# A change to a kernel

A Trainium2 kernel in raw Bass. Each change is traced through the code before it is run; then its result is given, and at the end why.

## The inputs

From the reference program:

~~~python
D_MODEL = 1024
BATCH = 1
SEQ = 256
DEPTH = 2
HEAD_DIM = 64
N_HEADS = 4
BRANCH_WIDTH = N_HEADS * HEAD_DIM
N_BRANCHES = 4
Q_BLOCK = 128
RMS_EPS = 1e-6
DSW_PATTERNS = ((128, 1), (512, 4), (2048, 16))
MLA_Q_RANK = 192
MLA_KV_RANK = 128
MLA_NOPE_DIM = 64
MLA_ROPE_DIM = 32
MLA_V_DIM = 64
ROPE_THETA = 10000.0
NSA_CMP_BLOCK = 32
NSA_CMP_STRIDE = 16
NSA_CMP_HIDDEN = 128
NSA_SEL_BLOCK = 64
NSA_TOP_N = 16
NSA_WINDOW = 512
NSA_KV_DIM = 64
NSA_FORCE_SCORE = 1e9
N_ALIBI_HEADS = 8
D_IN = sum(w for _, w in IN_SPLITS)
N_MIXERS = 2
N_ATTN_LAYERS = (DEPTH + 1) // 2
N_RWKV_LAYERS = DEPTH // 2
DA_HEADS = 8
DA_HEAD_DIM = D_MODEL // (2 * DA_HEADS)
DA_QBLOCK = 128
RMS_EPS_2 = 1e-5
RW_HEAD = 64
RW_HEADS = D_MODEL // RW_HEAD
RW_DECAY_LORA = max(32, int(round(1.8 * D_MODEL ** 0.5 / 32)) * 32)
RW_AAA_LORA = max(32, int(round(1.8 * D_MODEL ** 0.5 / 32)) * 32)
RW_MV_LORA = max(32, int(round(1.3 * D_MODEL ** 0.5 / 32)) * 32)
RW_GN_EPS = 64e-5
MOE_GROUPS = 4
def setup_inputs(seed=0):
    out = dict(first_inputs(seed))
    for name, value in second_inputs(seed + 1).items():
        if name != "x":
            out[name + "_2"] = value
    return out
def setup_inputs(seed=0):
    import zlib
    import numpy as np
    out = dict(_drawn_inputs(seed))
    spreads = {}
    factors = {'mla_q_norm': 7.563,
     'mla_kv_norm': 4.418,
     'nsa_b1': 8.0,
     'nsa_b2': 6.786,
     'b_merge': 8.0,
     'attn_subln_g_2': 6.259,
     'rw_w1_2': 8.0,
     'rw_w2_2': 8.0,
     'rw_a0_2': 5.66,
     'rw_k_k_2': 8.0,
     'rw_k_a_2': 7.034,
     'rw_lnx_g_2': 22.492,
     'rw_lnx_b_2': 24.318,
     'moe_rg_b_2': 8.0,
     'moe_re_b_2': 8.0}
    for name, (base, spread) in spreads.items():
        noise = np.random.default_rng([zlib.crc32(name.encode()), seed]).standard_normal(out[name].shape)
        drawn = base * np.exp(spread * noise) if base else spread * noise
        out[name] = __import__('jax').numpy.asarray(drawn.astype(out[name].dtype))
    for name, factor in factors.items():
        out[name] = (out[name] * factor).astype(out[name].dtype)
    return out
~~~

## The kernel

This version passes the check below. Parts that the changes do not touch are left out, as marked.

~~~python
import math
from contextlib import ExitStack
import numpy as np
import concourse.bass as bass
from concourse import mybir
F = mybir.dt.float32
ALU = mybir.AluOpType
ACT = mybir.ActivationFunctionType
AX = mybir.AxisListType.X
ADD, SUB, MUL, MAX, MIN = ALU.add, ALU.subtract, ALU.mult, ALU.max, ALU.min
P = 128
S = 256
D = 1024
NT = 2
KT = 8
L1 = 2
RING = 4
MORE = 4
# ... lines 19 to 36 left out
        for tt in range(NT):
# ... lines 38 to 40 left out
    per_tile("bc", np.stack([np.where(dist >= 0, -sl_c[h] * dist, NEG) for h in HORD]))
# ... lines 42 to 47 left out
    for tt in range(NT):
# ... lines 49 to 117 left out
        self.tiles, self.of = tiles, {}
        self.restart()
    def restart(self):
        self.next, self.free, self.held = 0, [()] * len(self.tiles), set()
# ... lines 122 to 127 left out
        old, self.free[i] = self.free[i], free
        self.of[name] = i
        return self.tiles[i], old
    def last(self, name):
        self.of[name] = len(self.tiles) - 1
# ... lines 133 to 135 left out
class Chunks:
    def __init__(self, sems):
        self.sems, self.at = sems, {}
    def landed(self, name):
        k, _, count = self.at.get(name, (0, None, 16))
        return self.sems[k], count
# ... lines 142 to 145 left out
def bc(ap, shape):
    return ap.to_broadcast(shape)
# ... lines 148 to 157 left out
def wcols(ap, kt, w):
    return ap[:, 0:kt * w].rearrange("p (k n) -> p k n", k=kt)
def memory(nc, T, out, ctx):
    m = Memory()
    tabs = tables()
    def sb(name, w, parts=P):
# ... lines 164 to 167 left out
    m.dve, m.act, m.pool, m.pe = Done(sem("dve_done")), Done(sem("act_done")), Done(sem("pool_done")), Done(sem("pe_done"))
    m.engines = (m.dve, m.act, m.pool, m.pe)
    m.ps = Slots([ctx.enter_context(nc.psum_tensor(f"ps{i}", [P, 1024], F))[:, :] for i in range(4)])
# ... lines 171 to 176 left out
    m.hb = sb("hb", 2 * D).rearrange("p (t d) -> p t d", t=NT)
    m.hT = sb("hT", 2 * D).rearrange("p (k s) -> p k s", k=KT)
# ... lines 179 to 182 left out
    def carve(w):
        a = arena[:, at[0]:at[0] + w]
        at[0] += w
        assert at[0] <= 21900, at[0]
        return a
# ... lines 188 to 196 left out
    m.idn = tab["idn"]
# ... lines 198 to 202 left out
    def vcol(name, k=0, parts=slice(0, P)):
        return m.vec[parts, VO[name] + k:VO[name] + k + 1]
    def rrow(name, w, off=0):
        return m.row[:, RO[name] + off:RO[name] + off + w]
    def sml(name, w):
        if name not in m.small_at:
            if m.small_next + w > 256:
                m.small_next = 0
            m.small_at[name] = m.small_next
            m.small_next += w
        o = m.small_at[name]
        return m.small[:, o:o + w]
    m.vcol, m.rrow, m.sml, m.VO = vcol, rrow, sml, VO
# ... lines 216 to 226 left out
    f.qT, f.kT = (carve(512).rearrange("p (j s) -> p j s", j=2) for _ in range(2))
    f.v = carve(512).rearrange("p (t n) -> p t n", t=NT)
    f.tmp = carve(1024)
# ... lines 230 to 234 left out
    f.sgates = [a.rearrange("p a b -> p (a b)") for a in (m.mT, m.hb, m.lnr)] + [arena[:, b0:b0 + 2048]]
# ... lines 236 to 241 left out
    f.qk, f.rp = (carve(512).rearrange("p (u n) -> p u n", u=16) for _ in range(2))
# ... lines 243 to 252 left out
    d = m.diff = Memory()
    d.qT, d.kT = (carve(2048).rearrange("p (h s) -> p h s", h=8) for _ in range(2))
    d.v, d.o = (carve(2048).rearrange("p (t n) -> p t n", t=NT) for _ in range(2))
# ... lines 256 to 262 stand in the diff
    e.gates, e.sel, e.pos = (carve(64).rearrange("p (t n) -> p t n", t=NT) for _ in range(3))
    e.flag, e.flag2 = (carve(16).bitcast(mybir.dt.int32) for _ in range(2))
    e.pad = carve(1)
# ... lines 266 to 271 left out
    e.hid = [m.hb[:, a, :] for a in range(2)]
    e.x2 = m.hb[:, 0, 0:512].rearrange("p (k e n) -> p k e n", k=KT, e=2)
    e.gu2, e.yb2 = m.hb[:, 0, 512:1024], m.hb[:, 1, 0:512]
    e.hs2, e.sg2 = (m.hb[:, 1, 512 + 256 * i:768 + 256 * i].rearrange("p (k a n) -> p k a n", k=4, a=2) for i in range(2))
# ... lines 276 to 289 left out
    r.rT, r.kT, r.kk, r.aT, r.Lc = (big() for _ in range(5))
# ... lines 291 to 302 left out
    r.S = [None, r.st.rearrange("p k n -> p (k n)"), tab["cz1"][:, 0:512], tab["cz1"][:, 512:1024]]
    return m
def tensor_program(t, m):
    pe, act, dve, pool = m.pe, m.act, m.dve, m.pool
    tab, idn, hT, x = m.tab, m.idn, m.hT, m.x
    ps = m.ps
    ps.restart()
    def mm(lst, name=None):
        for n, (o, l, r, first, last) in enumerate(lst):
            i = t.matmul(o, l, r, start=first, stop=last, skip_group_check=True)
            if n == len(lst) - 1:
                i.then_inc(*pe.one(name))
# ... lines 315 to 319 left out
    def tr(lst, name=None):
        for n, (o, a, e) in enumerate(lst):
            i = t.transpose(o, a, e)
            if n == len(lst) - 1:
                i.then_inc(*pe.one(name))
    def tile(name, *free):
        p, old = ps.take(name, *free)
        for engine, done in old:
            t.wait_ge(*engine(done))
        return p
    def proj_T(w, rhs, nk, outs):
        return [(o, w[:, k, c], rhs[:, k, :], k == 0, k == nk - 1) for o, c in outs for k in range(nk)]
    def proj_tok(lhs, w, nk, o, c):
        return [(o[i], lhs[:, k, i * P:(i + 1) * P], w[:, k, c], k == 0, k == nk - 1) for i in range(NT) for k in range(nk)]
# ... lines 334 to 362 left out
    def first_layer(l):
        f, L = m.first, f"l{l} "
        qT, kT, v, gates = f.qT, f.kT, f.v, []
# ... lines 366 to 368 left out
        def tok_major(name, wn, w, kw, c0, *free):
            p = tile(L + name, *free)
            o = p.rearrange("p (t n) -> p t n", t=NT)
            t.wait_ge(*m.w.landed(L + wn))
            mm(proj_tok(hT, wcols(m.w(L + wn), KT, kw), KT, [o[:, i, 0:w] for i in range(NT)], slice(c0, c0 + w)), L + name)
        def heads_T(name, wn, kw, c0, n, *free):
            p = tile(L + name, *free)
            t.wait_ge(*m.w.landed(L + wn))
            mm(proj_T(wcols(m.w(L + wn), KT, kw), hT, KT,
                      [(p[:, i * 256:(i + 1) * 256], slice(c0 + i * P, c0 + (i + 1) * P)) for i in range(2 * n)]), L + name)
        def fill(n=2):
            for _ in range(n):
# ... lines 381 to 385 left out
                t.wait_ge(*m.w.landed(wn))
                mm(proj_T(w, hT, KT, [(p[:, n_ * 256:(n_ + 1) * 256], slice((2 * (g % 2) + n_) * P, (2 * (g % 2) + n_ + 1) * P))
                                      for n_ in range(2)]), name)
        def score_qk(q, k):
            def go(p, i):
                SL = P * (i + 1)
                return [(p[:, hh * 512 + j * SL:hh * 512 + (j + 1) * SL], q[64 * hh:64 * hh + 64, j, i * P:(i + 1) * P],
                         k(hh, j)[:, 0:SL], True, True) for j in range(2) for hh in range(2)]
# ... lines 394 to 399 left out
        def merge(b):
            wn = L + f"branch{b}"
            w = wcols(m.w(wn), 2, D)
            for half in range(2):
                name = L + f"merge{b}{half}"
                p = tile(name, (dve, name + " out"))
                t.wait_ge(*m.w.landed(wn))
# ... lines 407 to 414 left out
        lst = proj_tok(hT, wcols(m.w(L + "in1"), KT, 512), KT, [o[:, i, :] for i in range(NT)], slice(0, 512))
        t.wait_ge(*m.w.landed(L + "in1"))
# ... lines 417 to 436 left out
        t.wait_ge(*dve(L + "b cq normed"))
# ... lines 438 to 443 left out
        lst = []
# ... lines 445 to 455 left out
        lst = []
# ... lines 457 to 480 left out
        t.wait_ge(*m.w.landed(L + "in4"))
        lst = [(p[:, 0:256], wv[:, k, 0:128], hT[:, k, :], k == 0, k == 7) for k in range(KT)]
# ... lines 483 to 490 left out
        lst = []
# ... lines 492 to 504 left out
        t.wait_ge(*m.w.landed(L + "nsa1"))
# ... lines 506 to 518 left out
        lst = [(p[64 * hh:64 * hh + 64, 0:32], m.w2n[l][:, 0, :], f.hid[:, 0, :], True, True) for hh in range(2)]
# ... lines 520 to 544 left out
        for s in range(2):
            w = S - s * P
            p = tile(L + f"d z{s}", (dve, L + f"d z{s}"))
            t.wait_ge(*act(L + "d kT"))
# ... lines 549 to 557 left out
        sp, lst = f.sp, []
# ... lines 559 to 569 left out
        lst = []
        for i in range(NT):
            for u, h in enumerate(HORD):
# ... lines 573 to 583 left out
        for i in range(NT):
            p = tile(L + f"out{i}", (dve, L + f"x{i}"))
            ws = [wcols(m.w(L + f"wout{half}"), KT, 512) for half in range(2)]
            for half in range(2):
                t.wait_ge(*m.w.landed(L + f"wout{half}"))
            for part in range(2):
                t.wait_ge(*dve(L + f"merged{part}"))
                lst = [(p[:, 512 * half:512 * half + 512], m.mT[:, k, i * P:(i + 1) * P], ws[half][:, k, :], k == 0, k == KT - 1)
                       for half in range(2) for k in range(4 * part, 4 * part + 4)]
                mm(lst, L + f"out{i}" if part else None)
    def final_norm(i):
# ... lines 595 to 613 stand in the diff
            t.wait_ge(*dve(f"{n} ln{i}"))
            tr([(p[:, k * P:(k + 1) * P], x[:, i, k * P:(k + 1) * P], idn) for k in range(KT)], name)
            p = tile(f"moe{l} route{i}", (dve, f"moe{l} logits{i}"))
            t.wait_ge(*act(name + " out a"))
            t.wait_ge(*dve(name + " out b"))
            mm([(p[:, 0:36], hT[:, k, i * P:(i + 1) * P], m.rw36[:, l, k, :], k == 0, k == KT - 1) for k in range(KT)], f"moe{l} route{i}")
# ... lines 620 to 646 stand in the diff
                 d.kT[64 * cc:64 * cc + 64, 2 * g + hl, 0:SL], True, True) for hl in range(2) for cc in range(2)], n)
        def back(g, i):
            n = f"da{g}{i} "
            a = (d.Sb, d.S2)[g % 2][i][:, 0:2 * P * (i + 1)]
            p = tile(n + "tr", (act, n + "pt"))
            t.wait_ge(*dve(n + "a"))
            tr([(p[:, c * P:(c + 1) * P], a[:, c * P:(c + 1) * P], idn) for c in range(2 * (i + 1))], n + "tr")
            p = tile(n + "pv", (act, n + "o"))
            t.wait_ge(*act(n + "pt"))
            lst = []
            for hl in range(2):
                for s in range(i + 1):
# ... lines 659 to 689 stand in the diff
        p = ps.last(M + "count")
        for i in range(NT):
            t.wait_ge(*dve(M + f"sel{i}"))
# ... lines 693 to 697 left out
        psum = ps.tiles
# ... lines 699 to 702 left out
        def gates_T(buf, name):
            tr([(buf[:, (2 * q + i) * P:(2 * q + i + 1) * P], e.og[q][:, i * P:(i + 1) * P], idn)
# ... lines 705 to 711 left out
        for half in range(2):
# ... lines 713 to 715 left out
        for pr in range(E // 2):
# ... lines 717 to 723 left out
            with t.If(many != 0):
                most = t.value_load(e.flag2[0:1, pr:pr + 1], min_val=0, max_val=1)
                with t.If(most != 0):
                    t.wait_ge(*dve(N + "all in"))
                    t.wait_ge(*act(N + "all in"))
                    for w in wg:
                        t.wait_ge(*m.w.landed(w))
# ... lines 731 to 741 left out
                    for w in wd:
                        t.wait_ge(*m.w.landed(w))
# ... lines 744 to 759 left out
                with t.Else():
# ... lines 761 to 772 left out
                    for q in range(4):
                        t.wait_ge(*m.w.landed(wg[q]))
# ... lines 775 to 782 left out
                    for q in range(2):
                        t.wait_ge(*m.w.landed(wd[q]))
# ... lines 785 to 796 left out
            with t.Else():
# ... lines 798 to 807 left out
                for q in range(4):
                    t.wait_ge(*m.w.landed(wg[q]))
# ... lines 810 to 817 left out
                for q in range(2):
                    t.wait_ge(*m.w.landed(wd[q]))
# ... lines 820 to 832 left out
        ps.free = [((dve, M + "experts"), (act, M + "experts"))] * 4
# ... lines 834 to 836 left out
    def rwkv():
        r = m.rw
        B = blocks(m)
        for half, n in enumerate(("rw in0", "rw in1")):
# ... lines 841 to 843 left out
        def proj(name, ready, src):
            for half in range(2):
                n = f"rw {name}{half}"
                p = tile(n, (act, n))
                t.wait_ge(*m.w.landed(n))
# ... lines 849 to 855 left out
        t.wait_ge(*m.w.landed("rw lora1"))
# ... lines 857 to 860 left out
        for base, n_ in ((0, "lw"), (64, "aT")):
            for half in range(2):
# ... lines 863 to 865 left out
                t.wait_ge(*m.w.landed("rw lora2"))
# ... lines 867 to 876 left out
        lst = [(p[:, 0:256], lv[:, k, 128:256], r.xb[:, k, :], k == 0, k == 7) for k in range(KT)]
        lst += [(p[0:32, 256:512], lv[:, k, 256:288], r.xb[:, k, :], k == 0, k == 7) for k in range(KT)]
        mm(lst, "rw g")
        ln = r.xx[:, 0:2, :]
        for n0 in range(0, 4, 2):
            p = tile(f"rw kk{n0}", (dve, f"rw kk{n0} out"))
            t.wait_ge(*dve("rw ln"))
# ... lines 884 to 892 left out
        t.wait_ge(*dve("rw rk"))
        mm([(p[:, i * 512 + 2 * k:i * 512 + 2 * k + 2], r.xa[:, k, i * P:(i + 1) * P], tab["hnd"], True, True)
            for i in range(NT) for k in range(KT)], "rw bon")
        def values(half):
            n = f"rw v{half}"
            p = tile(n, (act, n))
            o3 = p.rearrange("p (t n) -> p t n", t=NT)
            t.wait_ge(*m.w.landed(n))
# ... lines 901 to 926 left out
        t.wait_ge(*dve("rw kk out"))
# ... lines 928 to 1004 left out
        def chunk_own(i):
            name, d = f"rw{i} y0", B[i]
            p = tile(name, (act, name))
            mm([(blk_of(p, c, u), blk_of(d["rk"], c, at_(u)), blk_of(r.vt[:, i, :], c, u), u % 8 == 0, False)
# ... lines 1009 to 1018 left out
        def seen(i, chunks):
            name = f"rw{i} y1"
            p = tile(name, (dve, name))
            t.wait_ge(*dve(f"rw{i} R"))
            for c in chunks:
                t.wait_ge(*dve(f"rw S{2 * i + c}"))
            mm([(blk_of(p, c, 8 * a + k), r.rT[64 * a:64 * a + 64, k, i * P + 64 * c:i * P + 64 * c + 64],
                 blk_of(r.S[2 * i + c], a, k), True, True) for k in range(KT) for c in chunks for a in range(2)], name)
# ... lines 1027 to 1029 left out
        reads(1)
        scan(2)
        chunk_own(1)
# ... lines 1033 to 1046 stand in the diff
        first_layer(l)
    diff_attention()
    moe(0)
    rwkv()
    moe(1)
def blocks(m):
    r, B = m.rw, []
    for i in range(NT):
        slot = m.ring[m.spare[i]]
        d = {"P": slot[:, 0:2048], "rb": slot[:, 2048:3072], "rk": slot[:, 3072:4096], "Q": flat(m.mT if i else r.Lc),
             "Nm": flat(m.hT)[:, 1024 * i:1024 * i + 1024], "Dm": r.own[3 * i], "E": r.own[3 * i + 1], "ak": r.own[3 * i + 2],
             "mv": m.hb[:, i, :]}
# ... lines 1059 to 1065 left out
def vector_program(v, m):
    pe, act, dve, pool = m.pe, m.act, m.dve, m.pool
    tab, x, ps, sml, vcol, rrow = m.tab, m.x, m.ps, m.sml, m.vcol, m.rrow
# ... lines 1069 to 1071 left out
    def tt(o, a, b, op, name=None):
        after_own()
        v.tensor_tensor(o, a, b, op).then_inc(*dve.one(name))
    def ts(o, a, s1, s2, op0, op1, name=None):
        after_own()
        if op1 is None:
            v.tensor_scalar(o, a, s1, None, op0).then_inc(*dve.one(name))
        else:
            v.tensor_scalar(o, a, s1, s2, op0, op1).then_inc(*dve.one(name))
# ... lines 1081 to 1083 left out
    def red(o, a, op, name=None):
        after_own()
        v.tensor_reduce(o, a, AX, op).then_inc(*dve.one(name))
    def rec(o, a, name=None):
        after_own()
        v.reciprocal(o, a).then_inc(*dve.one(name))
# ... lines 1090 to 1092 left out
    def ms(o, val, name=None):
        after_own()
        v.memset(o, val).then_inc(*dve.one(name))
    def norm_in(l, i):
        n = f"norm{l}{i}"
        ss = sml(n, 1)
# ... lines 1099 to 1103 left out
        v.wait_ge(*act(n + " rms"))
# ... lines 1105 to 1111 left out
    def scores(n, T, p, Sb, SL, scale, bias, guard):
        s_ = Sb[:, 0:4 * SL]
        v.wait_ge(*pe(T + " score" + n))
# ... lines 1115 to 1143 left out
    def first_layer(l):
        f, L = m.first, f"l{l} "
        y, gate, tmp = f.y, f.gate, f.tmp
# ... lines 1147 to 1174 left out
        cq, cT, qk, rp = f.cq, f.cT, f.qk, f.rp
        v.wait_ge(*pe(L + "b c"))
        cp(cq, two(ps(L + "b c"), 352), L + "b cq")
        ss = sml(L + "b ss", 4)
# ... lines 1179 to 1181 left out
        v.wait_ge(*act(L + "b rms"))
# ... lines 1183 to 1255 left out
        o4 = f.ob.rearrange("p t (h n) -> p (t h) n", h=4)
# ... lines 1257 to 1292 left out
        for s in range(2):
            w = S - s * P
            v.wait_ge(*act(L + f"d ln{s}"))
# ... lines 1296 to 1318 left out
    def final_norm(i):
        n = f"fn{i}"
        ss = sml(n, 1)
        v.wait_ge(*pe(f"l1 out{i}"))
        tt(x[:, i, :], x[:, i, :], ps(f"l1 out{i}"), ADD, f"l1 x{i}")
        v.wait_ge(*act(n + " sq"))
        ts(ss, ss, 1.0 / D, 1e-6, MUL, ADD, n + " ms")
        v.wait_ge(*act(n + " rms"))
        rec(ss, ss)
        v.wait_ge(m.rows_landed, 16)
        stt(x[:, i, :], x[:, i, :], ss, m.lnr[:, 0, :], MUL, MUL, n + " x")
        v.wait_ge(*pe(n))
        cp(m.hT[:, 4:8, i * P:(i + 1) * P], ps(n)[:, 512:1024].rearrange("p (k s) -> p k s", k=4), n + " out b")
    def layer_norm(n, src, rows, tiles, name):
        ss = {i: sml(f"{n} ss{i}", 2) for i in tiles}
        for i in tiles:
            stt(x[:, i, :], x[:, i, :], ALPHA, src(i), MUL, ADD, f"{n} x{i}")
        for i in tiles:
            v.wait_ge(*act(f"{n} sum{i}"))
            ts(ss[i][:, 0:1], ss[i][:, 0:1], -1.0 / D, None, MUL, None, f"{n} mean{i}")
        for i in tiles:
            v.wait_ge(*act(f"{n} sq{i}"))
            ts(ss[i][:, 1:2], ss[i][:, 1:2], 1.0 / D, 1e-5, MUL, ADD, f"{n} var{i}")
        for i in tiles:
            v.wait_ge(*act(f"{n} std{i}"))
            rec(ss[i][:, 1:2], ss[i][:, 1:2])
# ... lines 1345 to 1360 stand in the diff
        cp(dst[:, 4:8, i * P:(i + 1) * P], ps(f"{n} oT{i}")[:, 512:1024].rearrange("p (k s) -> p k s", k=4), f"{n} oT{i} out b")
    def diff_attention():
        d = m.diff
        lam = sml("da lam", 4)
        for i in range(NT):
            final_norm(i)
        for n in range(2):
            tt(d.tmp[:, 0:64], rrow("lam", 64, 128 * n), rrow("lam", 64, 128 * n + 64), MUL)
            red(lam[:, n:n + 1], d.tmp[:, 0:64], ADD, "da lam" if n else None)
# ... lines 1370 to 1376 stand in the diff
            if g > 1:
                v.wait_ge(*pe(f"da{g - 2}{i} tr"))
            scores("", n, ps(f"da{g}{i} score"), (d.Sb, d.S2)[g % 2][i], P * (i + 1), 0.125, tab[f"cz{i}"], False)
        def back(g, i):
            n, SL = f"da{g}{i}", P * (i + 1)
            Sb, Pb = (d.Sb, d.S2)[g % 2][i], (d.Pb, d.P2)[g % 2][i]
            ri = sums("", n, False)
            ts(ri[:, 2:4], ri[:, 2:4], d.lneg, None, MUL, None)
# ... lines 1385 to 1413 stand in the diff
        mx, ix, m1, m2 = (a[:, i:i + 1] for a in (e.mx, e.ix, e.m1, e.m2))
        gl, el = lo[:, 0:4], lo[:, 4:36]
        def first_of(dst, val, rising, top):
            stt(eq, val, top, rising, ALU.is_ge, MUL)
            red(ix, eq, MAX)
            ts(dst, eq, ix, None, ALU.is_equal, None)
        v.wait_ge(*pe(M + f"route{i}"))
        tt(lo, ps(M + f"route{i}")[:, 0:36], rrow("mb", 36, 36 * l), ADD, M + f"logits{i}")
        red(mx, gl, MAX)
        g4, oh = eq[:, 0:4], e.g_oh[:, i]
        stt(g4, gl, mx, tab["rog"], ALU.is_ge, MUL)
        red(ix, g4, MAX)
        ts(oh, g4, ix, NEG, ALU.is_lt, MUL)
        tt(em.rearrange("p (g n) -> p g n", g=4), el.rearrange("p (g n) -> p g n", g=4), bc(oh.unsqueeze(2), [P, 4, 8]), ADD)
        red(m1, em, MAX)
        first_of(e.k1[:, i], em, tab["roe"], m1)
        stt(e2, e.k1[:, i], 2 * NEG, em, MUL, ADD)
        red(m2, e2, MAX)
        first_of(e.k2[:, i], e2, tab["roe"], m2)
        tt(e.sel[:, i], e.k1[:, i], e.k2[:, i], ADD, M + f"sel{i}")
    def gate_in(l):
        e, M = m.moe, f"moe{l} "
        tt(e.ex[:, :, 0:4], e.lo[:, :, 0:4], bc(e.mx.unsqueeze(2), [P, 2, 4]), SUB)
# ... lines 1437 to 1563 left out
    def rwkv():
        r = m.rw
        hT, xx, kT, kk, aT, Lc, lw, rT = m.hT, r.xx, r.kT, r.kk, r.aT, r.Lc, r.lw, r.rT
# ... lines 1567 to 1582 left out
        v.wait_ge(*act("rw kk"))
# ... lines 1584 to 1597 left out
        ln = xx[:, 0:2, :]
        v.wait_ge(*pe("rw norm"))
        ts(ln, two(ps("rw norm"), 256), 1e-24, None, MAX, None, "rw norm")
        v.wait_ge(*act("rw ln"))
        rec(ln, ln, "rw ln")
        kk4 = kk.rearrange("p (h n) s -> p n h s", h=2)
        for n0 in range(0, 4, 2):
            v.wait_ge(*pe(f"rw kk{n0}"))
# ... lines 1606 to 1628 left out
        def add(i, n, dst):
            v.wait_ge(*pe(f"rw{i} {n}"))
            tt(B[i][dst], B[i][dst], ps(f"rw{i} {n}"), ADD, f"rw{i} {n} out")
# ... lines 1632 to 1636 left out
        for step in (1, 2, 3):
# ... lines 1638 to 1659 left out
        def norm_ops(i):
# ... lines 1661 to 1665 left out
            def spread():
                ts(va, va, 1.0 / 64, 64e-5, MUL, ADD, n + " ms")
                v.wait_ge(*act(n + " rms"))
# ... lines 1669 to 1672 left out
            return [lambda: red(mu, h16, ADD), lambda: ts(mu, mu, 1.0 / 64, None, MUL, None), lambda: tt(h16, h16, wide(mu), SUB),
                    lambda: tt(sq, y, y, MUL), lambda: red(va, s16, ADD), spread, lambda: tt(h16, h16, wide(va), MUL), times_g,
                    lambda: tt(y, y, m.lnr[:, 1, :], ADD, f"rw rows{i}"),
                    lambda: tt(s16, vt.rearrange("p (h n) -> p h n", h=16), wide(r.bon[:, i, :]), MUL),
                    lambda: tt(y, y, sq, ADD), lambda: tt(y, y, gt, MUL, n + " normed")]
        norms = [norm_ops(i) for i in range(NT)]
        def decayed(c, src):
            tt(r.S[c + 1].rearrange("p (k n) -> p k n", k=KT), src.rearrange("p (k n) -> p k n", k=KT),
               bc(r.pc[:, :, c:c + 1], [P, KT, 64]), MUL, f"rw S{c + 1}")
# ... lines 1682 to 1691 left out
        def seen(i, rows):
            y4 = m.hb[rows, i, :].rearrange("p (k a n) -> p a k n", k=KT, a=2)
            v.wait_ge(*pe(f"rw{i} y1"))
            v.wait_ge(*act(f"rw{i} y0"))
            tt(y4, y4, ps(f"rw{i} y1")[rows].rearrange("p (a k n) -> p a k n", a=2, k=KT), ADD, f"rw{i} y1")
        v.wait_ge(*act("rw0 G"))
        decayed(0, B[0]["G"][:, 0:512])
        reads(0)
        state(1)
# ... lines 1701 to 1715 stand in the diff
        first_layer(l)
    diff_attention()
    moe(0)
    rwkv()
    moe(1)
def scalar_program(s, m):
    pe, act, dve = m.pe, m.act, m.dve
    T, tab, x, ps, sml, vcol = m.T, m.tab, m.x, m.ps, m.sml, m.vcol
# ... lines 1724 to 1726 left out
    def fn(o, a, f, name=None, bias=None, scale=1.0, acc=None):
        after_own()
        k = {"scale": scale}
        if bias is not None:
            k["bias"] = bias
        if acc is not None:
            k["accum_out"] = acc
        s.activation(o, a, f, **k).then_inc(*act.one(name))
    def cp(o, a, name=None):
        after_own()
        s.activation(o, a, ACT.Copy).then_inc(*act.one(name))
    def norm_in(l, i):
        n = f"norm{l}{i}"
        ss = sml(n, 1)
        if l:
            s.wait_ge(*dve(f"l0 x{i}"))
        fn(m.hb[:, i, :], x[:, i, :], ACT.Square, n + " sq", acc=ss)
        s.wait_ge(*dve(n + " ms"))
# ... lines 1745 to 1747 left out
        for k in range(4):
            fn(m.hT[:, k, i * P:(i + 1) * P], p[:, k * P:(k + 1) * P], ACT.Copy, n + " out a" if k == 3 else None,
               scale=vcol("norm_g", 8 * l + k))
# ... lines 1751 to 1756 left out
    def tile_out(name, dst, i):
        s.wait_ge(*pe(name))
        cp(dst[:, 0:4, i * P:(i + 1) * P], ps(name)[:, 0:512].rearrange("p (k s) -> p k s", k=4), name + " out a")
    def first_layer(l):
        f, L, gates = m.first, f"l{l} ", []
        tmp = f.tmp
# ... lines 1763 to 1781 left out
        def powers(T, was):
            for i in (1, 0):
                if was:
                    s.wait_ge(*pe(f"{was} tr{i}"))
                exps(str(i), T, m.Sb[i], m.Pb[i], P * (i + 1))
        def turned(T):
            for i in (1, 0):
                s.wait_ge(*pe(f"{T} tr{i}"))
# ... lines 1790 to 1801 left out
        cq, ss = f.cq, sml(L + "b ss", 4)
# ... lines 1803 to 1806 left out
        s.wait_ge(*dve(L + "b ms"))
# ... lines 1808 to 1813 left out
        s.wait_ge(*pe(L + "b qk"))
# ... lines 1815 to 1837 left out
        for i in (1, 0):
            s.wait_ge(*pe(L + f"s tr{i}"))
            exps(str(i), L + "n", m.Sb[i], m.Pb[i], 32)
        heads_out("d q", ((f.qT, "d qT"),))
        for i in (1, 0):
            s.wait_ge(*pe(L + f"n tr{i}"))
# ... lines 1844 to 1850 left out
        for i in range(2):
            s.wait_ge(*dve(L + f"d abs{i}"))
            fn(lg[i], lg[i], ACT.Exp, scale=-1.0)
        for i in range(2):
            fn(lg[i], lg[i], ACT.Ln, L + f"d ln{i}", bias=1.0)
# ... lines 1856 to 1865 left out
    def final_norm(i):
        n, ss = f"fn{i}", sml(f"fn{i}", 1)
        s.wait_ge(*dve(f"l1 x{i}"))
        fn(m.hb[:, i, :], x[:, i, :], ACT.Square, n + " sq", acc=ss)
        s.wait_ge(*dve(n + " ms"))
        fn(ss, ss, ACT.Sqrt, n + " rms")
        tile_out(n, m.hT, i)
    def layer_norm(n, tiles):
        ss = {i: sml(f"{n} ss{i}", 2) for i in tiles}
        for i in tiles:
            s.wait_ge(*dve(f"{n} x{i}"))
            fn(m.hb[:, i, :], x[:, i, :], ACT.Copy, f"{n} sum{i}", acc=ss[i][:, 0:1])
        for i in tiles:
            s.wait_ge(*dve(f"{n} mean{i}"))
            fn(m.hb[:, i, :], x[:, i, :], ACT.Square, f"{n} sq{i}", bias=ss[i][:, 0:1], acc=ss[i][:, 1:2])
# ... lines 1881 to 1891 stand in the diff
        d, lam = m.diff, sml("da lam", 4)
        for i in range(NT):
            final_norm(i)
        s.wait_ge(*dve("da lam"))
        fn(lam[:, 0:2], lam[:, 0:2], ACT.Exp, "da lam")
        units = [(g, i) for g in range(4) for i in (1, 0)]
        def qk_out(name, dst, half):
            n = f"da {name}{half}"
            s.wait_ge(*pe(n))
            cp(dst[:, 4 * half:4 * half + 4, :], ps(n).rearrange("p (h s) -> p h s", h=4), n)
        def v_out(half):
            n = f"da v{half}"
            s.wait_ge(*pe(n))
            cp(d.v[:, :, 512 * half:512 * half + 512], ps(n).rearrange("p (t n) -> p t n", t=NT), n)
        def front(g, i):
            if g > 1:
                s.wait_ge(*dve(f"da{g - 2}{i} p read"))
            exps("", f"da{g}{i}", (d.Sb, d.S2)[g % 2][i], (d.Pb, d.P2)[g % 2][i], P * (i + 1))
        def back(g, i):
            n = f"da{g}{i} "
            s.wait_ge(*pe(n + "tr"))
# ... lines 1913 to 1939 stand in the diff
        g4 = e.ex[:, :, 0:4]
        s.wait_ge(*dve(M + "gates in"))
# ... lines 1942 to 1948 left out
        def last(o, a, count, name):
            after_own()
            s.activation(o, a, ACT.Copy).then_inc(*act.to(count, name))
# ... lines 1952 to 2003 left out
    def rwkv():
# ... lines 2005 to 2029 left out
        ln, sg = r.xx[:, 0:2, :], r.xx[:, 2:4, :]
# ... lines 2031 to 2046 left out
        for half in range(2):
# ... lines 2048 to 2050 left out
        def out(i, n, dst, mark=" out"):
            s.wait_ge(*pe(f"rw{i} {n}"))
            cp(dst, ps(f"rw{i} {n}"), f"rw{i} {n}{mark}")
        def powers(i, step):
            s.wait_ge(*pe(f"rw{i} pw{step} d"))
# ... lines 2056 to 2083 left out
            cp(B[i]["G"][:, 0:w], ps(f"rw{i} G")[:, 0:w], f"rw{i} G")
        for i in range(NT):
            out(i, "y0", m.hb[:, i, :], "")
# ... lines 2087 to 2098 stand in the diff
    s.wait_ge(m.consts_landed, 32)
    s.wait_ge(m.x_landed, 16)
    for l in range(L1):
# ... lines 2102 to 2109 left out
def gpsimd_program(g, m):
    pe, act, dve, pool = m.pe, m.act, m.dve, m.pool
    def rows(i):
# ... lines 2113 to 2121 left out
    rows(0)
    g.wait_ge(*dve("fn1 x"))
    rows(1)
    for l in range(2):
# ... lines 2126 to 2133 left out
        if l == 0:
            g.wait_ge(*dve(M + "end"))
            rows(4)
            for i in range(NT):
                d = blocks(m)[i]
                for src, dst in (("n", "Y"), ("d", "X")):
# ... lines 2140 to 2142 left out
                    g.tensor_tensor(u3(d[dst]), u3(d[src]), bc(m.tab["i64"].unsqueeze(1), [P, 16, 64]), ADD).then_inc(
# ... lines 2144 to 2146 left out
def sync_program(y, m):
    T, pe, act, dve = m.T, m.pe, m.act, m.dve
    ring, count, free = list(m.ring) + m.moe.lent, [0] * (RING + MORE), [None] * (RING + MORE)
# ... lines 2150 to 2156 left out
        free[k] = ((pe, freed),)
# ... lines 2158 to 2221 left out
        for half in range(2):
# ... lines 2223 to 2226 left out
    for half in range(2):
# ... lines 2228 to 2242 left out
    for half in range(2):
# ... lines 2244 to 2247 left out
    for half in range(2):
        cols(f"rw r{half}", wr[0], 512 * half, 512, f"rw r{half}")
    for half in range(2):
# ... lines 2251 to 2253 left out
        free[k] = ((pe, "rw bulk"),)
        order.append(k)
    for half in range(2):
        cols(f"rw wo{half}", T["rw_w_o_2"][0], 512 * half, 512, "rw out1")
    experts(1, "rw end")
def program(nc, T, out):
    with ExitStack() as ctx:
# ... lines 2261 to 2263 left out
        for _ in range(2):
# ... lines 2265 to 2281 left out
        def _(eng):
            tensor_program(eng, m)
        @block.vector
# ... lines 2285 to 2292 stand in the diff
        out[n] = o
        o += w
    return out
def row_layout():
    o, out = 0, {}
    for n, w in _ROWS:
# ... lines 2299 to 2302 left out
def packed(a, widths):
    lead, (k, n) = a.shape[:-2], a.shape[-2:]
    a = a.reshape(-1, k // P, P, n).transpose(0, 2, 1, 3)
    out, o = [], 0
    for w in widths:
        out.append(a[:, :, :, o:o + w].reshape(len(a), P, -1))
        o += w
    assert o == n
    return np.concatenate(out, axis=2).reshape(*lead, P, -1)
def layout(i):
    def colmaj(a):
        return np.ascontiguousarray(a.reshape(-1, P).T)
    tabs = tables()
    qn = np.zeros((L1, 256), np.float32)
    qn[:, :192] = i["mla_q_norm"]
    v = {
        "norm_g": colmaj(i["norm_g"]), "qn": colmaj(qn), "kvn": colmaj(i["mla_kv_norm"]), "nb1": colmaj(i["nsa_b1"]),
# ... lines 2320 to 2328 stand in the diff
    rows = np.tile(np.concatenate([r[n] for n, _ in _ROWS])[None], (P, 1))
    pairs = [(i["final_norm_g"], i["final_norm_g"])]
    pairs += [(i["ln1_g_2"][0], i["ln1_b_2"][0]), (i["ln2_g_2"][0], i["ln2_b_2"][0]), (i["ln1_g_2"][1], i["ln1_b_2"][1]),
# ... lines 2332 to 2334 left out
    arrays = {
        "x": i["x"], "vecs": vecs, "rows": rows, "lrows": lrows,
# ... lines 2337 to 2339 left out
        "pos": i["nsa_pos"].transpose(0, 1, 3, 2).reshape(L1, P, 32),
# ... lines 2341 to 2350 left out
    for n in ("moe_w_gu_2", "moe_w_down_2"):
        a = i[n].reshape(2, E // 2, 2, -1, P, D)
        arrays[n] = a.transpose(0, 1, 4, 3, 2, 5).reshape(2, E // 2, P, -1)
# ... lines 2354 to 2364 left out
~~~

## The check

Each version is built for the chip and then run in the instruction-level simulator with its race detector on. The run must end, and the outputs must be finite and agree with the reference within bounds. A version can fail by a data race, a semaphore race, a deadlock, NaN or inf, wrong values, a read of memory that it has not written, or a refusal by the build. The simulator fills memory that was never written with NaN and refuses most reads of bytes that still belong to an earlier tile.

## Change 1, to the kernel above

~~~diff
--- before.py
+++ after.py
@@ -256,7 +256,7 @@
     d.oT = carve(2048).rearrange("p (k s) -> p k s", k=KT)
     d.Sb, d.Pb, d.PTb = ([carve(512), carve(1024)] for _ in range(3))
     d.S2, d.P2 = ([carve(512), carve(1024)] for _ in range(2))
-    d.tmp, d.lneg, d.sub = carve(256), carve(1), carve(128)
+    d.tmp, d.lneg, d.sub = carve(256), carve(1), carve(1)
     at[0] = 0
     e = m.moe = Memory()
     e.acc = m.mT.rearrange("p k s -> p (k s)").rearrange("p (t d) -> p t d", t=NT)
@@ -595,19 +595,21 @@
         p = tile(f"fn{i}", (act, f"fn{i} out a"), (dve, f"fn{i} out b"))
         t.wait_ge(*dve(f"fn{i} x"))
         tr([(p[:, k * P:(k + 1) * P], x[:, i, k * P:(k + 1) * P], idn) for k in range(KT)], f"fn{i}")
-    def out_proj(n, l, srcT, parts):
-        for i, part in parts:
-            part()
-            p = tile(f"{n} out{i}", (dve, f"{n} ln{i}"))
-            ps.held.add(ps.of[f"{n} out{i}"])
+    def product(n, srcT, i, part, ks):
+        name = f"{n} out{i}"
+        if ks[0] == 0:
+            tile(name, (dve, f"{n} ln{i}"))
+            ps.held.add(ps.of[name])
             for half in range(2):
                 t.wait_ge(*m.w.landed(f"{n} wo{half}"))
-            t.wait_ge(*act(f"{n} oT{i} out a"))
-            t.wait_ge(*dve(f"{n} oT{i} out b"))
-            mm([(p[:, 512 * half:512 * half + 512], srcT[:, k, i * P:(i + 1) * P], wcols(m.w(f"{n} wo{half}"), KT, 512)[:, k, :],
-                 k == 0, k == KT - 1) for half in range(2) for k in range(KT)], f"{n} out{i}")
+        p = ps(name)
+        t.wait_ge(*act(part + " out a"))
+        t.wait_ge(*dve(part + " out b"))
+        mm([(p[:, 512 * half:512 * half + 512], srcT[:, k, i * P:(i + 1) * P], wcols(m.w(f"{n} wo{half}"), KT, 512)[:, k, :],
+             k == 0, k == KT - 1) for half in range(2) for k in ks], name if ks[-1] == KT - 1 else None)
+    def join(n, l, tiles):
         pe.name(f"{n} end")
-        for i, _ in parts:
+        for i in tiles:
             ps.held.discard(ps.of[f"{n} out{i}"])
             name = f"{n} xT{i}"
             p = tile(name, (act, name + " out a"), (dve, name + " out b"))
@@ -620,27 +622,29 @@
     def diff_attention():
         d = m.diff
         units = [(g, i) for g in range(4) for i in (1, 0)]
-        def proj_qk(name, half):
+        def opened(n, part, *free):
+            if part == 0:
+                tile(n, *free)
+                ps.held.add(ps.of[n])
+                t.wait_ge(*m.w.landed(n))
+            else:
+                ps.held.discard(ps.of[n])
+            return ps(n)
+        def proj_qk(name, half, part):
             n = f"da {name}{half}"
-            p = tile(n, (act, n))
-            t.wait_ge(*m.w.landed(n))
-            mm(proj_T(wcols(m.w(n), KT, 512), hT, KT, [(p[:, c * 256:(c + 1) * 256], slice(c * P, (c + 1) * P)) for c in range(4)]), n)
-        def proj_v(half, behind=None):
+            p = opened(n, part, (act, n))
+            mm(proj_T(wcols(m.w(n), KT, 512), hT, KT, [(p[:, c * 256:(c + 1) * 256], slice(c * P, (c + 1) * P))
+                                                       for c in (2 * part, 2 * part + 1)]), n if part else None)
+        def proj_v(half, i):
             n = f"da v{half}"
-            p = tile(n, (act, n))
-            o3 = p.rearrange("p (t n) -> p t n", t=NT)
-            lst = proj_tok(hT, wcols(m.w(n), KT, 512), KT, [o3[:, i, :] for i in range(NT)], slice(0, 512))
-            t.wait_ge(*m.w.landed(n))
-            for i in range(NT):
-                if i and behind:
-                    behind()
-                t.wait_ge(*act(f"fn{i} out a"))
-                t.wait_ge(*dve(f"fn{i} out b"))
-                mm(lst[KT * i:KT * i + KT], n if i else None)
+            p = opened(n, i, (act, n))
+            t.wait_ge(*act(f"fn{i} out a"))
+            t.wait_ge(*dve(f"fn{i} out b"))
+            mm([(p[:, i * 512:(i + 1) * 512], hT[:, k, i * P:(i + 1) * P], wcols(m.w(n), KT, 512)[:, k, :], k == 0, k == KT - 1)
+                for k in range(KT)], n if i else None)
         def score(g, i):
             SL, n = P * (i + 1), f"da{g}{i} score"
             p = tile(n, (dve, f"da{g}{i} sc"))
-            ps.held.add(ps.of[n])
             t.wait_ge(*act(f"da q{g // 2}"))
             t.wait_ge(*act(f"da k{g // 2}"))
             mm([(p[:, cc * 512 + hl * SL:cc * 512 + (hl + 1) * SL], d.qT[64 * cc:64 * cc + 64, 2 * g + hl, i * P:(i + 1) * P],
@@ -659,31 +663,51 @@
                     c, h = hl * (i + 1) + s, 2 * g + hl
                     lst.append((p[:, hl * P:(hl + 1) * P], d.PTb[i][:, c * P:(c + 1) * P], d.v[:, s, h * P:(h + 1) * P], s == 0, s == i))
             mm(lst, n + "pv")
+        def oT(i, half):
+            name = f"da oT{i}{half}"
+            p = tile(name, (act, name + " out a"), (dve, name + " out b"))
+            t.wait_ge(*dve(f"da o{i}{half} normed"))
+            tr([(p[:, (k // 2 * 4 + k % 2) * P:(k // 2 * 4 + k % 2 + 1) * P], d.o[:, i, (4 * half + k) * P:(4 * half + k + 1) * P], idn)
+                for k in range(4)], name)
+        def out(i, half):
+            product("da", d.oT, i, f"da oT{i}{half}", range(4 * half, 4 * half + 4))
         final_norm(0)
-        proj_v(0, lambda: final_norm(1))
-        proj_qk("q", 0)
-        proj_qk("k", 0)
+        proj_v(0, 0)
+        final_norm(1)
+        proj_v(0, 1)
+        for name in "qk":
+            for part in range(2):
+                proj_qk(name, 0, part)
         score(*units[0])
-        among = {1: lambda: proj_qk("q", 1), 2: lambda: proj_qk("k", 1), 3: lambda: proj_v(1)}
-        for n, un in enumerate(units):
-            if n in among:
-                among[n]()
-            if n + 1 < len(units):
-                score(*units[n + 1])
-            ps.held.discard(ps.of[f"da{un[0]}{un[1]} score"])
-            if n > 1:
-                back(*units[n - 2])
-        back(*units[-2])
-        def part(i):
-            def go():
-                name = f"da oT{i}"
-                p = tile(name, (act, name + " out a"), (dve, name + " out b"))
-                t.wait_ge(*dve(f"da o{i} normed"))
-                tr([(p[:, k * P:(k + 1) * P], d.o[:, i, k * P:(k + 1) * P], idn) for k in range(KT)], name)
-                if i:
-                    back(*units[-1])
-            return go
-        out_proj("da", 0, d.oT, [(i, part(i)) for i in (1, 0)])
+        proj_qk("q", 1, 0)
+        score(*units[1])
+        proj_qk("q", 1, 1)
+        score(*units[2])
+        back(*units[0])
+        proj_qk("k", 1, 0)
+        back(*units[1])
+        score(*units[3])
+        proj_qk("k", 1, 1)
+        back(*units[2])
+        proj_v(1, 0)
+        score(*units[4])
+        back(*units[3])
+        proj_v(1, 1)
+        score(*units[5])
+        oT(1, 0)
+        back(*units[4])
+        score(*units[6])
+        out(1, 0)
+        back(*units[5])
+        score(*units[7])
+        oT(0, 0)
+        back(*units[6])
+        out(0, 0)
+        back(*units[7])
+        for i in (1, 0):
+            oT(i, 1)
+            out(i, 1)
+        join("da", 0, (1, 0))
     def moe(l):
         e, M = m.moe, f"moe{l} "
         sel = e.sel
@@ -1033,14 +1057,13 @@
         pe.name("rw bulk")
         seen(0, (1,))
         seen(1, (0, 1))
-        def part(i):
-            def go():
-                name = f"rw oT{i}"
-                p = tile(name, (act, name + " out a"), (dve, name + " out b"))
-                t.wait_ge(*dve(f"rw o{i} normed"))
-                tr([(p[:, k * P:(k + 1) * P], m.hb[:, i, k * P:(k + 1) * P], idn) for k in range(KT)], name)
-            return go
-        out_proj("rw", 1, r.kT, [(i, part(i)) for i in range(NT)])
+        for i in range(NT):
+            name = f"rw oT{i}"
+            p = tile(name, (act, name + " out a"), (dve, name + " out b"))
+            t.wait_ge(*dve(f"rw o{i} normed"))
+            tr([(p[:, k * P:(k + 1) * P], m.hb[:, i, k * P:(k + 1) * P], idn) for k in range(KT)], name)
+            product("rw", r.kT, i, name, range(KT))
+        join("rw", 1, range(NT))
     t.wait_ge(m.consts_landed, 32)
     t.wait_ge(m.x_landed, 16)
     for l in range(L1):
@@ -1345,16 +1368,14 @@
             v.wait_ge(m.rows_landed, 16 * (rows + 1))
             stt(x[:, i, :], x[:, i, :], ss[i][:, 0:1], m.lnr[:, 0, :], ADD, MUL)
             stt(x[:, i, :], x[:, i, :], ss[i][:, 1:2], m.lnr[:, 1, :], MUL, ADD, name(i))
-    def out_proj(n, l, rows, parts):
-        for _, part in parts:
-            part()
+    def join(n, l, rows, tiles):
         dve.name(f"{n} end")
-        for i, _ in parts:
+        for i in tiles:
             v.wait_ge(*pe(f"{n} out{i}"))
             layer_norm(f"{n}{i}", lambda _: ps(f"{n} out{i}"), rows, (i,), lambda i: f"{n} ln{i}")
             v.wait_ge(*pe(f"{n} xT{i}"))
             cp(m.hT[:, 4:8, i * P:(i + 1) * P], ps(f"{n} xT{i}")[:, 512:1024].rearrange("p (k s) -> p k s", k=4), f"{n} xT{i} out b")
-        for i, _ in parts:
+        for i in tiles:
             route(l, i)
     def oT_out(n, dst, i):
         v.wait_ge(*pe(f"{n} oT{i}"))
@@ -1370,7 +1391,7 @@
         v.wait_ge(*act("da lam"))
         tt(lam[:, 2:3], lam[:, 1:2], lam[:, 0:1], SUB)
         ts(d.lneg, lam[:, 2:3], 0.2, None, SUB, None)
-        ts(d.sub, rrow("subln", 128), 0.8, None, MUL, None)
+        ts(d.sub, vcol("subln"), 0.8, None, MUL, None, "da sub")
         units = [(g, i) for g in range(4) for i in (1, 0)]
         def front(g, i):
             n = f"da{g}{i}"
@@ -1385,29 +1406,46 @@
             tt(Sb[:, 0:4 * SL].rearrange("p (u n) -> p u n", u=4), Pb[:, 0:4 * SL].rearrange("p (u n) -> p u n", u=4),
                bc(ri.unsqueeze(2), [P, 4, SL]), MUL, n + " p read")
             tt(Sb[:, 0:2 * SL], Sb[:, 0:2 * SL], Sb[:, 2 * SL:4 * SL], ADD, n + " a")
-        for n, un in enumerate(units):
-            front(*un)
-            if n > 1:
-                back(*units[n - 2])
-        back(*units[-2])
-        def part(i):
-            def go():
-                o8 = d.o[:, i, :].rearrange("p (h n) -> p h n", h=8)
-                h8 = m.hb[:, i, :].rearrange("p (h n) -> p h n", h=8)
-                ss = sml(f"da o{i}", 8)
-                v.wait_ge(*act(f"da3{i} o"))
-                tt(h8, o8, o8, MUL)
-                red(ss, h8, ADD)
-                ts(ss, ss, 1.0 / 128, 1e-5, MUL, ADD, f"da o{i} ms")
-                v.wait_ge(*act(f"da o{i} rms"))
-                rec(ss, ss)
-                tt(o8, o8, bc(ss.unsqueeze(2), [P, 8, 128]), MUL)
-                tt(o8, o8, bc(d.sub.unsqueeze(1), [P, 8, 128]), MUL, f"da o{i} normed")
-                oT_out("da", d.oT, i)
-                if i:
-                    back(*units[-1])
-            return go
-        out_proj("da", 0, 1, [(i, part(i)) for i in (1, 0)])
+        def heads(i, half, a):
+            return a[:, i, 512 * half:512 * half + 512].rearrange("p (h n) -> p h n", h=4)
+        def squares(i, half):
+            o4, h4, ss = heads(i, half, d.o), heads(i, half, m.hb), sml(f"da o{i}{half}", 4)
+            v.wait_ge(*act(f"da{2 * half + 1}{i} o"))
+            tt(h4, o4, o4, MUL)
+            red(ss, h4, ADD)
+            ts(ss, ss, 1.0 / 128, 1e-5, MUL, ADD, f"da o{i}{half} ms")
+        def normed(i, half):
+            o4, ss = heads(i, half, d.o), sml(f"da o{i}{half}", 4)
+            v.wait_ge(*act(f"da o{i}{half} rms"))
+            rec(ss, ss)
+            tt(o4, o4, bc(ss.unsqueeze(2), [P, 4, 128]), MUL, f"da o{i}{half} normed")
+        def oT_half(i, half):
+            n = f"da oT{i}{half}"
+            v.wait_ge(*pe(n))
+            ts(d.oT[:, 4 * half + 2:4 * half + 4, i * P:(i + 1) * P], ps(n)[:, 512:768].rearrange("p (k s) -> p k s", k=2), d.sub, None,
+               MUL, None, n + " out b")
+        for n in range(4):
+            front(*units[n])
+            back(*units[n])
+        squares(1, 0)
+        normed(1, 0)
+        front(*units[4])
+        squares(0, 0)
+        back(*units[4])
+        normed(0, 0)
+        front(*units[5])
+        oT_half(1, 0)
+        front(*units[6])
+        back(*units[5])
+        back(*units[6])
+        front(*units[7])
+        oT_half(0, 0)
+        back(*units[7])
+        for i in (1, 0):
+            squares(i, 1)
+            normed(i, 1)
+            oT_half(i, 1)
+        join("da", 0, 1, (1, 0))
     def route(l, i):
         e, M = m.moe, f"moe{l} "
         lo, eq, em, e2 = e.lo[:, i], e.eq[:, i], e.em[:, i], e.e2[:, i]
@@ -1701,15 +1739,13 @@
         reads(1)
         state(2)
         seen(0, slice(64, P))
-        def part(i):
-            def go():
-                if i:
-                    seen(1, slice(0, P))
-                for step in norms[i]:
-                    step()
-                oT_out("rw", r.kT, i)
-            return go
-        out_proj("rw", 1, 4, [(i, part(i)) for i in range(NT)])
+        for i in range(NT):
+            if i:
+                seen(1, slice(0, P))
+            for step in norms[i]:
+                step()
+            oT_out("rw", r.kT, i)
+        join("rw", 1, 4, range(NT))
     v.wait_ge(m.consts_landed, 32)
     v.wait_ge(m.x_landed, 16)
     for l in range(L1):
@@ -1881,11 +1917,9 @@
         for i in tiles:
             s.wait_ge(*dve(f"{n} var{i}"))
             fn(ss[i][:, 1:2], ss[i][:, 1:2], ACT.Sqrt, f"{n} std{i}")
-    def out_proj(n, parts):
-        for _, part in parts:
-            part()
+    def join(n, tiles):
         act.name(f"{n} end")
-        for i, _ in parts:
+        for i in tiles:
             layer_norm(f"{n}{i}", (i,))
             tile_out(f"{n} xT{i}", m.hT, i)
     def diff_attention():
@@ -1913,27 +1947,47 @@
             cp(d.PTb[i][:, 0:2 * P * (i + 1)], ps(n + "tr")[:, 0:2 * P * (i + 1)], n + "pt")
             s.wait_ge(*pe(n + "pv"))
             cp(d.o[:, i, 2 * g * P:(2 * g + 2) * P], ps(n + "pv")[:, 0:256], n + "o")
-        among = {1: lambda: qk_out("q", d.qT, 1), 2: lambda: qk_out("k", d.kT, 1), 3: lambda: v_out(1)}
+        def rms(i, half):
+            ss = sml(f"da o{i}{half}", 4)
+            s.wait_ge(*dve(f"da o{i}{half} ms"))
+            fn(ss, ss, ACT.Sqrt, f"da o{i}{half} rms")
+        def oT_half(i, half):
+            n = f"da oT{i}{half}"
+            s.wait_ge(*pe(n))
+            fn(d.oT[:, 4 * half:4 * half + 2, i * P:(i + 1) * P], ps(n)[:, 0:256].rearrange("p (k s) -> p k s", k=2), ACT.Copy,
+               n + " out a", scale=d.sub)
         v_out(0)
         qk_out("q", d.qT, 0)
         qk_out("k", d.kT, 0)
-        for n, un in enumerate(units):
-            if n in among:
-                among[n]()
-            front(*un)
-            if n > 1:
-                back(*units[n - 2])
-        back(*units[-2])
-        def part(i):
-            def go():
-                ss = sml(f"da o{i}", 8)
-                s.wait_ge(*dve(f"da o{i} ms"))
-                fn(ss, ss, ACT.Sqrt, f"da o{i} rms")
-                tile_out(f"da oT{i}", d.oT, i)
-                if i:
-                    back(*units[-1])
-            return go
-        out_proj("da", [(i, part(i)) for i in (1, 0)])
+        front(*units[0])
+        front(*units[1])
+        qk_out("q", d.qT, 1)
+        back(*units[0])
+        front(*units[2])
+        back(*units[1])
+        front(*units[3])
+        qk_out("k", d.kT, 1)
+        back(*units[2])
+        rms(1, 0)
+        back(*units[3])
+        front(*units[4])
+        rms(0, 0)
+        v_out(1)
+        s.wait_ge(*dve("da sub"))
+        oT_half(1, 0)
+        back(*units[4])
+        front(*units[5])
+        front(*units[6])
+        back(*units[5])
+        oT_half(0, 0)
+        back(*units[6])
+        front(*units[7])
+        rms(1, 1)
+        back(*units[7])
+        oT_half(1, 1)
+        rms(0, 1)
+        oT_half(0, 1)
+        join("da", (1, 0))
     def moe(l):
         e, M = m.moe, f"moe{l} "
         psum = ps.tiles
@@ -2087,12 +2141,10 @@
         def rms(i):
             s.wait_ge(*dve(f"rw o{i} ms"))
             fn(r.va[i], r.va[i], ACT.Sqrt, f"rw o{i} rms")
-        def part(i):
-            def go():
-                rms(i)
-                tile_out(f"rw oT{i}", r.kT, i)
-            return go
-        out_proj("rw", [(i, part(i)) for i in range(NT)])
+        for i in range(NT):
+            rms(i)
+            tile_out(f"rw oT{i}", r.kT, i)
+        join("rw", range(NT))
     s.dma_start(x, T["x"].rearrange("b (t p) d -> p (b t) d", p=P)).then_inc(m.x_landed, 16)
     s.dma_start(m.tcom, T["tcom"]).then_inc(m.consts_landed, 16)
     s.dma_start(m.vec, T["vecs"]).then_inc(m.consts_landed, 16)
@@ -2285,8 +2337,8 @@
         def _(eng):
             vector_program(eng, m)
 _VECS = (("norm_g", 16), ("qn", 4), ("kvn", 2), ("nb1", 4), ("nb2", 2), ("bm", 64), ("mu", 48), ("w0", 8), ("a0", 8),
-         ("kk", 8), ("ka", 8), ("rk", 8))
-_ROWS = (("subln", 128), ("lam", 256), ("mb", 72), ("nb2v", 128))
+         ("kk", 8), ("ka", 8), ("rk", 8), ("subln", 1))
+_ROWS = (("lam", 256), ("mb", 72), ("nb2v", 128))
 def vec_layout():
     o, out = 0, {}
     for n, w in _VECS:
@@ -2320,9 +2372,10 @@
         "nb2": colmaj(np.concatenate([i["nsa_b2"][:, 0], i["nsa_b2"][:, 0]], axis=1)), "bm": colmaj(i["b_merge"]),
         "mu": colmaj(i["rw_mu_2"]), "w0": colmaj(i["rw_w0_2"]), "a0": colmaj(i["rw_a0_2"]), "kk": colmaj(i["rw_k_k_2"]),
         "ka": colmaj(i["rw_k_a_2"]), "rk": colmaj(i["rw_r_k_2"]),
+        "subln": colmaj(i["attn_subln_g_2"]),
     }
     r = {
-        "subln": i["attn_subln_g_2"].reshape(-1), "lam": i["attn_lambda_2"].reshape(-1),
+        "lam": i["attn_lambda_2"].reshape(-1),
         "mb": np.concatenate([i["moe_rg_b_2"], i["moe_re_b_2"]], axis=1).reshape(-1), "nb2v": i["nsa_b2"][:, 1].reshape(-1),
     }
     vecs = np.concatenate([v[n] for n, _ in _VECS], axis=1)
~~~

### Trace

1. Diff, in order.
- Memory: `d.sub` shrinks from 128 columns to 1.
- PE: `out_proj` splits into `product` (halves of k) and `join`. `opened` holds a PSUM slot across two parts of q, k or v. Scores are no longer held. `oT` turns one half of the heads. The unit order is written out by hand.
- rw on all engines: the same calls without closures.
- DVE: `squares`, `normed`, `oT_half`, a `"da sub"` mark and a new order.
- ACT: `rms`, `oT_half` with `scale=d.sub`, a new order.
- Host: `subln` moves from `_ROWS` to `_VECS`.

2. `d.sub`. Does the one column hold the right factors, and who writes it? `colmaj` of 128 values gives [128, 1], matching `("subln", 1)`. After a transpose of one 128-wide head block, the partition is the index within the head, so a per-partition factor is what `bc(d.sub...)` applied along the free axis before. `v.wait_ge(m.consts_landed, 32)` precedes `vcol("subln")`. DVE writes it under `"da sub"`, and ACT has `s.wait_ge(*dve("da sub"))` before its first `oT_half`. A [P,1] `scale` on `ACT.Copy` is also the form of `scale=vcol("norm_g", ...)`; the Trainium skill's ScalarE page allows per-partition scale pointers. The declarations of `m.vec` and of the DRAM shapes are left out. The arena only shrinks.

3. Accumulation bits. The slots are [P,1024] fp32, two banks each. q/k part 0 writes c=0,1 in columns 0:512, and part 1 writes c=2,3 in 512:1024. Within a bank, c=0 finishes all eight k before c=1 starts, so clearing bits loses no open sum. v part i writes bank i. `product` with ks 0..3 starts each bank once at k==0; ks 4..7 continue with start False. Does another tile land in that slot between? `ps.held.add(ps.of[name])` precedes it and the discard stands in `join`. For q/k/v the discard is in part 1, and reuse waits for `(act, n)`. In program order the part 1 matmuls come before any new tile. This closes.

4. `oT` columns: k=0,1 at 0,128; k=2,3 at 512,640. ACT reads 0:256 into chunks 4*half, +1; DVE reads 512:768 into +2, +3. They use different banks, so no bank is shared. `product` waits for `part + " out a"` and `" out b"`, named `da oT10` and so on, exactly as written by both `oT_half`s.

5. Slots and deadlock. The body of `take` is left out; with round robin over four slots that skips held ones, from slot 0 (u0=(0,1), u1=(0,0), u2=(1,1), ... u7=(3,0)): fn0 0, v0 1, fn1 2, q0 3, k0 0, score0 1, q1 2, score1 3, score2 0, tr0 1, pv0 2, k1 3, tr1 0, pv1 1, score3 2, tr2 3, pv2 0, v1 1, score4 2, tr3 3, pv3 0, score5 1, oT10 2, tr4 3, pv4 0, score6 1, out1 2 held, tr5 3, pv5 0, score7 1, oT00 3, tr6 0, pv6 1, out0 3 held, tr7 0, pv7 1, oT11 0, oT01 1.

6. First trips. pv0 needs ACT's q1 copy, which follows front1. ACT front1 needs DVE front1, behind DVE back0, which needs only exp0 from ACT front0. score1 is already issued, so it goes. tr1 needs sc2; score2 precedes it on PE, and DVE reaches front2 after back1. tr2 needs ACT k1, behind ACT front3; score3 was issued earlier and its slot needs only o0. No cycle.

7. Middle. score5 takes slot 1 and waits for ACT v1. Before v1 ACT has front4 (score4 issued) and rms00, which needs `squares(0,0)`, which waits for `da10 o`, which is back3 on ACT, already passed. rms10 before ACT back3 needs `squares(1,0)`, which waits for o of unit 2, done. oT10 waits for sc4 and normed10, both reachable. ACT's oTh10 stands before back4, and PE issues oT10 before back4. score6 waits for sc5; DVE front5 follows normed00, whose rms is issued. DVE front6 precedes back5 and needs score6, which PE issues before tr5. Closed.

8. Last. oT00 waits for pt5, which ACT gives before its oTh00. pv6 waits for sc7; DVE reaches front7 after back6 and score7 is issued. out0 waits for DVE oTh00, just after front7. tr7 needs back7 and so exp7, after ACT back6, whose pv6 is ahead on PE. ACT rms11 sits before back7 and needs `squares(1,1)`, which is after DVE back7 but waits only for `da31 o`. oT11 takes slot 0 with pt7; ACT back7 is ahead of its oTh11. oT01 takes slot 1 with o7. All terminate.

9. SBUF reuse. Does front(g) overwrite Sb under a transpose? `v.wait_ge(*pe(f"da{g - 2}{i} tr"))` covers Sb/S2, and the ACT wait for `p read` of g-2 covers Pb/P2. PTb[i] has a single copy: ACT rewrites it after `tr` of the next g, and the PE order has the previous pv before that tr; the Trainium skill's TensorE page states that matmuls start and complete in program order. This closes.

10. Does pv4 read `d.v` half 1 before it is copied? `v_out(1)` stands before ACT back4, and PE waits for `act(n + "pt")` of unit 4, a later ACT count; the Trainium skill's PSUM page calls the ScalarE queue strict FIFO. q1 and k1 are waited for in `score` by name.

11. `d.o` half 0 is finished when `da1{i} o` arrives, since g=0 of the same i comes earlier on ACT. Later ACT writes go to other columns. `m.hb` scratch: DVE had waited for `fn{i} sq`, and ACT touches `hb` again only in `join`, after a DVE mark. The `sml` names total 4×4 columns, as 2×8 before.

12. Names and weights. `"da out0"` remains the last output product and `"da end"` follows it. The rw `product` with `range(KT)` issues the same waits and matmuls. wo is needed earlier, but the printed use order still puts v1 before wo. The `sync_program` lines for da are left out. `ps.last` is written after both `sel` waits, which imply that route, xT and out tiles are all read.

13. Forecast: no fault found. The riskiest new access is the second half of the accumulation into `da out{i}`, closed by `ps.held.add(ps.of[name])`, with the single copy of PTb next. Among what remains open are the omitted body of `take`, declarations and sync lines.

Verdict before the run: it passes the check (chance of passing: 85 in 100).

### Result

The version passed the check. It also gave the right result on a Trainium2 chip.

## Why change 1 passed

A near version failed with a data race:

~~~text
PsumBankConflict: PSUM bank conflict (core 0): DVE READ(ps2) and the earlier Activation READ(ps2) both use PSUM bank 4, partitions 0-31, and nothing orders them: the earlier instruction is Activation instruction #297 and engine DVE is only synchronized with Activation instructions through #296.
Prior Instruction I-1418 : ACT Activation wait:S[act_done]>=293 out=[dt.float32@arena_set+8320:[[21900, 128], [256, 2], [1, 128]]] in=[dt.float32@ps2_set:[[1024, 128], [1, 256]], 0, dt.float32@arena_set+18177:[[21900, 128], [1, 1]], 0] func=ActivationFunctionType.Copy  update:S[act_done]++1
[cut]
~~~

From that version to this one:

~~~diff
--- before.py
+++ after.py
@@ -668,5 +668,6 @@
             p = tile(name, (act, name + " out a"), (dve, name + " out b"))
             t.wait_ge(*dve(f"da o{i}{half} normed"))
-            tr([(p[:, k * P:(k + 1) * P], d.o[:, i, (4 * half + k) * P:(4 * half + k + 1) * P], idn) for k in range(4)], name)
+            tr([(p[:, (k // 2 * 4 + k % 2) * P:(k // 2 * 4 + k % 2 + 1) * P], d.o[:, i, (4 * half + k) * P:(4 * half + k + 1) * P], idn)
+                for k in range(4)], name)
         def out(i, half):
             product("da", d.oT, i, f"da oT{i}{half}", range(4 * half, 4 * half + 4))
@@ -1422,5 +1423,5 @@
             n = f"da oT{i}{half}"
             v.wait_ge(*pe(n))
-            ts(d.oT[:, 4 * half + 2:4 * half + 4, i * P:(i + 1) * P], ps(n)[:, 256:512].rearrange("p (k s) -> p k s", k=2), d.sub, None,
+            ts(d.oT[:, 4 * half + 2:4 * half + 4, i * P:(i + 1) * P], ps(n)[:, 512:768].rearrange("p (k s) -> p k s", k=2), d.sub, None,
                MUL, None, n + " out b")
         for n in range(4):
~~~

The easiest place to break is the split evacuation of `oT`. ACT and DVE both wait only for the same transpose, `pe(n)`, and then read the same PSUM tile with no wait between them. They must therefore sit in different banks.

A tile is `[P, 1024]` fp32, two 2 KiB banks. `(k // 2 * 4 + k % 2) * P` puts the four blocks at columns 0, 128, 512 and 640. ACT reads `ps(n)[:, 0:256]` in the first bank and DVE reads `ps(n)[:, 512:768]` in the second.

The near version packed the blocks with `k * P`, and DVE read `[:, 256:512]`, so both engines read the first bank. Its message reports exactly that: DVE and Activation reads of `ps2`, both in bank 4, with DVE synchronized only through Activation #296 and the read being #297.

The printed ACT instruction writes `arena_set+8320`, which is `d.oT` at 8192 plus 128, so it is `oT_half(1, 0)`. Its scale at 18177 is `d.sub`. The DVE instruction is cut; it is likely the `ts` of `oT_half(1, 0)`.

The deciding rule, stated by the message and by the Trainium skill's PSUM page, is that two engines may not use one bank and quadrant unordered, even when both read. Disjoint columns do not help. The page measured such ScalarE and VectorE reads as a hardware error.

The trace in hindsight. The forecast was right. Step 4 decided it: blocks at 0, 128, 512 and 640, ACT on 0:256, DVE on 512:768, different banks. Its slot 2 for `oT10` in step 5 agrees with `ps2` in the near version's message. Step 13 ranked the held accumulation and `PTb` as riskiest; the near run shows a break at the place closed in step 4. Step 5 rested on the left-out body of `take`, step 2 on left-out declarations, and step 12 on the left-out `sync_program` lines; the pass shows that none of these broke the run. It also settles the deadlock questions of steps 6 to 8 for this order.

To carry over. When a change shrinks a PSUM tile's contents and two engines still evacuate parts of it without a wait between them, work out the bank of each part: both being reads, or using disjoint columns, does not make one bank safe.
